# A change to a kernel

A Trainium2 kernel in raw Bass. Each change is traced through the code before it is run; then its result is given, and at the end why.

## The inputs

From the reference program:

~~~python
D_MODEL = 1024
BATCH = 1
SEQ = 1024
DEPTH = 1
PLE_DIM = 256
MIX_WIDTH = D_MODEL
POOL_WIDTH = MIX_WIDTH // 2
POOL_WINDOWS = (2, 4, 8, 16)
N_POOL_GROUPS = len(POOL_WINDOWS)
POOL_GROUP = POOL_WIDTH // N_POOL_GROUPS
HEAD_DIM = 64
ATTN_WIDTH = MIX_WIDTH - POOL_WIDTH
N_Q_HEADS = ATTN_WIDTH // HEAD_DIM
N_KV_HEADS = 2
GQA_GROUP = N_Q_HEADS // N_KV_HEADS
KV_WIDTH = N_KV_HEADS * HEAD_DIM
IN_WIDTH = POOL_WIDTH + ATTN_WIDTH + 2 * KV_WIDTH
WINDOW = 128
BLOCK = 128
D_FF = 4 * D_MODEL
LN_EPS = 1e-5
DEEPNORM_ALPHA = (2 * DEPTH) ** 0.25
DEEPNORM_BETA = (8 * DEPTH) ** -0.25
NEG_INF = -1e30
CHUNK = 64
N_PREV_CHUNKS = 8
BAND = (N_PREV_CHUNKS + 1) * CHUNK
H_A = 8
H_B = 8
W_A = H_A * HEAD_DIM
W_B = H_B * HEAD_DIM
W_MIX = W_A + W_B
W_IN = 3 * W_MIX
REL_CLIP = 128
SB_BLOCK = 128
D_FF_2 = 2816
CONV_WIDTH = 3
N_MOD = 6
EPS = 1e-6
_drawn_inputs = setup_inputs
def setup_inputs(seed=0):
    out = dict(first_inputs(seed))
    for name, value in second_inputs(seed + 1).items():
        if name != "x":
            out[name + "_2"] = value
    return out
def setup_inputs(seed=0):
    import zlib
    import numpy as np
    out = dict(_drawn_inputs(seed))
    spreads = {}
    factors = {'attn_sinks': 8.0, 'ln1_b': 2.676, 'b_ple_gate': 8.0, 'conv_b_2': 5.569}
    for name, (base, spread) in spreads.items():
        noise = np.random.default_rng([zlib.crc32(name.encode()), seed]).standard_normal(out[name].shape)
        drawn = base * np.exp(spread * noise) if base else spread * noise
        out[name] = __import__('jax').numpy.asarray(drawn.astype(out[name].dtype))
    for name, factor in factors.items():
        out[name] = (out[name] * factor).astype(out[name].dtype)
    return out
~~~

## The kernel

This version passes the check below. Parts that the changes do not touch are left out, as marked.

~~~python
import concourse.bass as bass
from concourse import mybir
from contextlib import ExitStack
F32 = mybir.dt.float32
F32R = mybir.dt.float32r
I32 = mybir.dt.int32
ALU = mybir.AluOpType
ACT = mybir.ActivationFunctionType
ds = bass.ds
P = 128
D = 1024
S = 1024
KT = D // P
RT = S // P
HB = 512
# ... lines 16 to 39 left out
def stream_table():
    table, unit, tile, chunk, loads = {}, 0, 0, 0, [0, 0]
    for name, n, units in SEGMENTS:
        rows, at = [], list(loads)
# ... lines 44 to 58 left out
SEG = stream_table()
class Chain:
    def __init__(self, eng, sem):
        self.eng, self.sem, self.base, self.n, self.at = eng, sem, 0, 0, None
    def enter(self, i, per):
        self.base += self.n
        self.at, self.per, self.n = i, per, 0
    def leave(self, times):
        assert self.n == self.per, (self.n, self.per)
        self.base, self.at, self.n = self.base + times * self.per, None, 0
# ... lines 69 to 75 left out
def build(nc, x, p, w_in, w_pool, pool_scale, attn_sinks, w_out, ln1_g, ln1_b, w_ff1, w_ff2,
# ... lines 77 to 83 left out
    with ctx:
        ctx.enter_context(nc.allow_non_contiguous_dma("per-feature vectors go to partitions"))
        def sem(name):
            return ctx.enter_context(nc.semaphore(name))
# ... lines 88 to 94 left out
        KB = 1024
# ... lines 96 to 99 left out
        R_S = region(20 * KB)
        R_W = region(10 * KB)
# ... lines 102 to 132 left out
        st_hi = place("st_hi", [P, 2, 10, P], F32R, R_S)
        st_lo = place("st_lo", [P, 2, 10, P], F32R, R_S + 10 * KB)
        raw = place("raw", [P, 2, 10 * P], F32, R_W)
# ... lines 136 to 192 left out
        ident_r = small("ident_r", [P, P], F32R)
        drop_r = small("drop_r", [P, P], F32R)
# ... lines 195 to 227 left out
        pd = ctx.enter_context(nc.psum_tensor("pd", [P, 2, 2 * HB], F32))
# ... lines 229 to 232 left out
        raw_in = [sem("raw_in0"), sem("raw_in1")]
        split_hi = sem("split_hi")
        w_ready = sem("w_ready")
# ... lines 236 to 324 left out
        b_s = sem("b_s")
        b_keep = sem("b_keep")
        b_stick = sem("b_stick")
# ... lines 328 to 346 left out
            return {"h1": 0, "h2": 8}[name]
        TILE = {n: SEG[n]["tile"] for n in SEG}
        CH = {n: SEG[n]["chunk"] for n in SEG}
        UN = {n: SEG[n]["unit"] for n in SEG}
        T_FF, T_UP = TILE["ffa"], TILE["upa"]
        NC2 = SEG["up"]["n"]
        order = [s_[0] for s_ in SEGMENTS]
        TPJ, n_ = {}, 0
# ... lines 355 to 361 stand in the diff
            hh, qt, c = BSTEPS[z % NB]
            nt = qt - 3 if c else min(qt + 1, 4)
            return z // NB, hh, qt, c, nt, 0 if c else qt + 1 - nt
        def half_of(z):
            pair, hh, qt = stick_step(z)[:3]
            return pair * 4 + qt // 4 * 2 + hh
        def half_ended(z):
            return half_of(z) if 0 <= z < NS and stick_step(z)[2:4] in ((3, 0), (7, 1)) else None
        JOBS1 = [("Q", 0), ("Q", 1)]
        JOBS2 = [("V", 0), ("V", 1), ("Q", 0), ("Q", 1), ("K", 0), ("K", 1), ("T", 0), ("T", 1)]
        NJ1, NJ2, NL2 = len(JOBS1), len(JOBS2), 6
        def job_plan(jobs, before, steps, total):
            work = [(e, kind, half, k) for e, (kind, half) in enumerate(jobs) if kind != "T" for k in range(KT)]
            parts = [[] for _ in range(total)]
            rest = work[before:]
            for g, w in enumerate(rest):
                parts[g * steps // len(rest)].append(w)
            for e, (kind, half) in enumerate(jobs):
                if kind == "T":
                    parts[total - 2 + half].append((e, kind, half, KT - 1))
# ... lines 382 to 389 left out
        PLAN_B = job_plan(JOBS2, 0, 21, NB)
        ALONE = [("V", 0), ("Q", 0), ("V", 1), ("Q", 1), ("K", 0), ("K", 1), ("T", 0), ("T", 1)]
# ... lines 392 to 394 left out
        def ended(part):
            return [(e, kind, half) for e, kind, half, k in part if k == KT - 1]
        def unit_of(name, i, c):
            seg = SEG[name]
            u, slot, load, t = seg["rows"][c]
            def val(per, base):
                return base if i is None else i * per + base
            if u == "M":
                j = sum(r_[0] == "M" for r_ in seg["rows"][:c])
                hi, lo = mv_hi[:, j % 4, :], mv_lo[:, j % 4, :]
                free = (m_rows, val(8, 8 * CH[name])) if j == 0 else None
                if name == "out2":
                    hi, lo = (w0_hi[:, j, :], w0_lo[:, j, :]) if j < 4 else (w1_hi[:, j - 4, :], w1_lo[:, j - 4, :])
                    free = (c0_done, 16) if j >= 4 else None
            else:
                T = TILE[name] + t
                nk = 10 if name == "gate" else 8
                hi = st_hi[:, T % 2, 0:nk, :].rearrange("p k n -> p (k n)")
                lo = st_lo[:, T % 2, 0:nk, :].rearrange("p k n -> p (k n)")
                free = (tile_done, val(seg["tiles"], T - 1))
                if (name, c) == ("in2a", 1):
                    hi, lo = (w_[:, :, :].rearrange("p k n -> p (k n)") for w_ in (wq_hi, wq_lo))
# ... lines 417 to 422 stand in the diff
        @block.sync
        def _(sp):
            w_in_t = w_in.rearrange("(k p) n -> p k n", p=P)
            ff1_t = w_ff1.rearrange("(k p) n -> p k n", p=P)
            gate_t = w_ple_gate.rearrange("(k p) n -> p k n", p=P)
            ple_t = w_ple.rearrange("(k p) n -> p k n", p=P)
            in2_t = w_in2.rearrange("(k p) n -> p k n", p=P)
            up_t = w_up.rearrange("(k p) n -> p k n", p=P)
            def raw_k(slot, a, b):
                return raw[:, slot, a * P:b * P].rearrange("p (k n) -> p k n", n=P)
            def room(name, i, c):
                g = UN[name] + c
                if i is None:
                    if g >= 2:
                        sp.wait_ge(w_ready, g - 1)
                else:
                    sp.wait_ge(w_ready, i * SEG[name]["units"] + (g - 1))
            for c, (u, slot, _, _) in enumerate(SEG["in"]["rows"]):
# ... lines 441 to 444 left out
                if c < 6:
                    col = c * P if c < 4 else 1024 + (c - 4) * P
                    sp.dma_start(raw_k(slot, 0, 8), w_in_t[:, :, col:col + P]).then_inc(raw_in[slot], 16)
                else:
                    for hh in range(2):
                        col = 512 + 64 * (c - 6) + 256 * hh
                        sp.dma_start(raw_k(slot, 0, 8)[:, :, 64 * hh:64 * hh + 64],
                                     w_in_t[:, :, col:col + 64]).then_inc(raw_in[slot], 16)
# ... lines 453 to 462 left out
            def out_unit(c):
                room("out", None, c)
                slot = SEG["out"]["rows"][c][1]
                if c < 4:
                    sp.dma_start(raw[:, slot, 0:D], w_out[c * P:(c + 1) * P, :]).then_inc(raw_in[slot], 16)
                else:
                    for hh in range(2):
                        at = HB + 64 * (c - 4) + 256 * hh
                        sp.dma_start(raw[64 * hh:64 * hh + 64, slot, 0:D], w_out[at:at + 64, :])\
                            .then_inc(raw_in[slot], 16)
# ... lines 473 to 482 left out
            def ff_units(name, i, i0):
                m, t = 0, 0 if name == "ffa" else 3
                for c, (u, slot, _, _) in enumerate(SEG[name]["rows"]):
                    room(name, None if isinstance(i, int) else i, c)
                    sp.sem_inc(loads, 1)
                    if u == "S":
                        sp.dma_start(raw_k(slot, 0, 8), ff1_t[:, :, ds((i * 4 + (4 * i0 + t)) * P, P)])\
                            .then_inc(raw_in[slot], 16)
                        t += 1
                    else:
                        sp.dma_start(raw[:, slot, 0:D], w_ff2[ds((i * 4 + (4 * i0 + m)) * P, P), :])\
                            .then_inc(raw_in[slot], 16)
# ... lines 495 to 499 left out
            with sp.Fori(0, SEG["gate"]["n"]) as i:
                for c, (u, slot, _, _) in enumerate(SEG["gate"]["rows"]):
                    room("gate", i, c)
                    sp.dma_start(raw_k(slot, 0, 8), gate_t[:, :, ds((i * 2 + c) * P, P)]).then_inc(raw_in[slot], 16)
                    sp.dma_start(raw_k(slot, 8, 10), ple_t[:, :, ds((i * 2 + c) * P, P)]).then_inc(raw_in[slot], 16)
            def in2_load(name, base, i, c):
                _, slot, _, _ = SEG[name]["rows"][c]
                room(name, i, c)
                at = (base + (c + 2) % 3 * 512) // P + c // 3
                sp.dma_start(raw_k(slot, 0, 8), in2_t[:, :, ds((i * 2 + at) * P, P)]).then_inc(raw_in[slot], 16)
# ... lines 510 to 519 left out
            for c, (u, slot, _, _) in enumerate(SEG["out2"]["rows"]):
                if c == 4:
                    sp.wait_ge(b_pv, 3 * NB)
                    sp.dma_start(rows3[:, :, :], x_mid.rearrange("(r p) n -> p r n", p=P)).then_inc(mid_in, 16)
                room("out2", None, c)
                sp.dma_start(raw[:, slot, 0:D], w_out2[c * P:(c + 1) * P, :]).then_inc(raw_in[slot], 16)
            def up_load(name, i, c, base, t, m):
                _, slot, _, _ = SEG[name]["rows"][c]
# ... lines 528 to 530 left out
                if m is None:
                    col = (at * 4 + (base + t // 2 + (t % 2) * (DFF2 // P))) * P
                    sp.dma_start(raw_k(slot, 0, 8), up_t[:, :, ds(col, P)]).then_inc(raw_in[slot], 16)
                else:
                    sp.dma_start(raw[:, slot, 0:D], w_down[ds((at * 4 + (base + m)) * P, P), :])\
                        .then_inc(raw_in[slot], 16)
# ... lines 537 to 555 left out
        def _(pool):
            def split(name, i, c):
                seg = SEG[name]
                u, slot, load, t = seg["rows"][c]
                g, size = UN[name] + c, 8 * P
                at = 0 if i is None else i
                def val(per, base):
                    return base if i is None else at * per + base
                pool.wait_ge(raw_in[slot], val(seg["per"][slot], load))
                if u == "M":
                    m = sum(r_[0] == "M" for r_ in seg["rows"][:c])
                    j, ch = m % 4, CH[name] + m // 4
                    if name == "out" and m == 0:
                        pool.wait_ge(s_done, 48)
                    if name == "out" and m >= 4:
                        if m == 4:
                            pool.wait_ge(pv_done, 64)
                        hi, lo = mw_hi[:, j, :], mw_lo[:, j, :]
                    else:
                        if j == 0 and ch > 0:
                            pool.wait_ge(m_rows, val(8, 8 * ch))
                        hi, lo = mv_hi[:, j, :], mv_lo[:, j, :]
                else:
                    T = TILE[name] + t
                    if name == "in2a" and (i, c) == (0, 2):
                        pool.wait_ge(tile_done, TILE["in2a"])
                        pool.wait_ge(ple_done, KT)
                    elif name in ("in2a", "in2b"):
                        w = T - TILE["in2a"] - 2
                        pool.wait_ge(jb_done, val(2 * NJ2, 4 * NJ1 + NJ2 * (w // 3) + 2 * (w % 3) + 2))
                    elif name == "in" and T >= 8:
                        pool.wait_ge(jb_done, NJ1 * (T - 7))
                    elif i is not None or T >= 2:
                        pool.wait_ge(tile_done, val(seg["tiles"], T - 1))
                    at_slot = (T + 1) % 2 if name in ("in2a", "in2b") else T % 2
                    hi = st_hi[:, at_slot, 0:size // P, :].rearrange("p k n -> p (k n)")
                    lo = st_lo[:, at_slot, 0:size // P, :].rearrange("p k n -> p (k n)")
                src = raw[:, slot, 0:size]
                nk = size // P
                pool.tensor_tensor(hi.rearrange("p (k n) -> p k n", n=P), src.rearrange("p (k n) -> p k n", n=P),
                                   ones[:, :].unsqueeze(1).to_broadcast([P, nk, P]), ALU.mult).then_inc(split_hi, 1)
                pool.wait_ge(split_hi, val(seg["units"], g + 1))
                pool.tensor_tensor(lo, src, hi.bitcast(F32), ALU.subtract).then_inc(w_ready, 1)
# ... lines 599 to 620 left out
            split("in", None, 0)
            split("in", None, 1)
# ... lines 623 to 630 left out
            pool.affine_select(out=bias1[:, :, :], in_=bias1[:, :, :], compare_op=ALU.is_gt, fill=-BIG,
                               base=0, pattern=[[0, 8], [1, 2 * P]], channel_multiplier=-1).then_inc(consts, 1)
            for name in ("in", "out"):
                for c in range(2 if name == "in" else 0, SEG[name]["units"]):
                    split(name, None, c)
            for c in range(2):
                split("ffa", None, c)
            pool.wait_ge(w_ready, UN["in2a"] + 2)
# ... lines 639 to 647 stand in the diff
            def passes(out_ap, a_hi, a_lo, b_hi, b_lo, start, stop, check=False):
                pe.matmul(out_ap, a_hi, b_hi, start=start, stop=False, skip_group_check=check)
                pe.matmul(out_ap, a_hi, b_lo, start=False, stop=False, skip_group_check=check)
                return pe.matmul(out_ap, a_lo, b_hi, start=False, stop=stop, skip_group_check=check)
            def transposes(name, src, kts, halves=(0, 1)):
                for half in halves:
                    for n, kt in enumerate(kts):
                        job = TPJ[name] + half * len(kts) + n
                        if job >= 4:
                            pe.wait_ge(tp_lo, job - 3)
                        for r in range(4):
                            last = pe.transpose(pt[:, job % 4, r * P:(r + 1) * P],
                                                src[:, half * 4 + r, kt * P:(kt + 1) * P], ident[:, :])
                        last.then_inc(tp_done, 1)
            def turn_job(name, half, n):
                job, src = TPJ[name] + 8 * half + n, rows3 if name == "m2" else acc
                kt = block_of(name, n)
                pe.wait_ge(tp_lo, job - 3)
                for r in range(4):
                    last = pe.transpose(pt[:, job % 4, r * P:(r + 1) * P],
                                        src[:, half * 4 + r, kt * P:(kt + 1) * P], ident[:, :])
# ... lines 669 to 690 left out
            def first_tiles(name, unit, ch):
                pe.wait_ge(w_ready, unit + 2)
# ... lines 693 to 714 left out
            def tile(i, per_u, u, per_t, t, rows=None, halves=None):
                pe.wait_ge(w_ready, i * per_u + (u + 1))
                if not isinstance(i, int) or t + per_t * i >= 2:
                    pe.wait_ge(t_free, i * per_t + (t - 1))
                if rows is not None:
                    pe.wait_ge(m_free, i * 8 + rows)
# ... lines 721 to 738 left out
            pe.wait_ge(w_ready, 1)
# ... lines 740 to 773 left out
            def jobs1(j, part):
                for e, _, half, k in part:
                    if k == 0:
                        if half == 0:
                            pe.wait_ge(w_ready, 7 + j)
# ... lines 779 to 783 left out
            def jobs2(i, q, part):
                for e, kind, half, k in part:
                    if k == 0 or kind == "T":
                        if kind != "T" and half == 0:
                            pe.wait_ge(w_ready, i * 6 + (UN["in2a"] + 3 * q + e // 2 + 1))
# ... lines 789 to 802 left out
            def soft_pair(W, prob, pT_hi, pT_lo, kv, st, i, per, pair, qk_ready, v_ready, before, beside):
                (q_hi, q_lo), (k_hi, k_lo), v = kv["q"], kv["k"], kv["v"]
                def scores(s):
                    hh, qt = s // 8, s % 8
                    n = min(qt, W - 1) + 1
                    k0 = (qt - n + 1) * P
# ... lines 809 to 827 left out
                def outputs(s):
                    hh, qt = s // 8, s % 8
                    n = min(qt, W - 1) + 1
                    if s == 0:
                        v_ready()
                        if st or pair:
                            pe.wait_ge(o_done, i * 2 + pair)
                    if s == 8:
                        pe.wait_ge(o_head, i * 2 + (pair + 1))
# ... lines 837 to 869 left out
            def scores1(g):
                j, hh, qt, n = step1(g)
# ... lines 872 to 876 left out
                b, k0 = slice(64 * hh, 64 * hh + 64), (qt + 1 - n) * P
                passes(pd[:, 1, g % 2 * HB:g % 2 * HB + n * P], q_hi[b, qt * P:(qt + 1) * P],
                       q_lo[b, qt * P:(qt + 1) * P], k_hi[b, k0:k0 + n * P],
                       k_lo[b, k0:k0 + n * P], True, True, True).then_inc(s_done, 1)
# ... lines 881 to 895 left out
            def outputs1(g):
                j, hh, qt, _ = step1(g)
# ... lines 898 to 902 left out
                if qt in (1, 4) and f:
                    pe.wait_ge(o_evac, 2 * f - (qt == 1))
# ... lines 905 to 930 left out
            def out_chunks(ch, u, hi, lo, name, tiles, second=None):
                for c in range(2):
                    pe.wait_ge(w_ready, u + 4 * c + 4)
# ... lines 934 to 972 left out
            def ff_chunk(i, last=False):
                for j in (2, 3):
                    chunk_tile("ff", i, j, 4, 4, T_FF, 8 * CH["ff"] if j < 3 else None)
                if not last:
                    chunk_tile("ff", i, 4, 4, 4, T_FF)
                    pe.wait_ge(x_used, i * 4 + (T_FF + 4))
                    pe.wait_ge(w_ready, i * 8 + (UN["ff"] + 4))
# ... lines 980 to 985 left out
                else:
                    def waits(r):
                        pe.wait_ge(t_free, i * 4 + (T_FF + 4 - r))
                        pe.wait_ge(m_free, i * 8 + (8 * CH["ff"] + r - 1))
                        if r:
                            pe.wait_ge(x_used, i * 4 + (T_FF + 3))
                            pe.wait_ge(w_ready, UN["ffb"] + 4)
# ... lines 993 to 1005 left out
            def gate_tile(c):
                slot = c % 2
                pe.wait_ge(w_ready, UN["gate"] + c + 1)
                pe.wait_ge(t_free, TILE["gate"] + c - 1)
# ... lines 1010 to 1017 left out
            def ple_tile(c):
                if c >= 2:
                    pe.wait_ge(ple_free, c)
                pe.wait_ge(w_ready, UN["gate"] + c + 1)
# ... lines 1022 to 1065 left out
            pe.wait_ge(t_free, TILE["gate"] + 7)
# ... lines 1067 to 1072 left out
            pe.wait_ge(w_ready, UN["in2a"] + 2)
            for half in range(2):
                if half:
                    pe.wait_ge(t_free, TILE["in2a"])
# ... lines 1077 to 1082 left out
            pe.wait_ge(w_ready, UN["in2a"] + 3)
# ... lines 1084 to 1087 left out
            for half in range(2):
                pe.wait_ge(jb_lo, 4 * NJ1 + 3 + half)
                for r in range(4):
                    last = pe.transpose(pd[:, 0, half * HB + r * P:half * HB + (r + 1) * P],
# ... lines 1092 to 1102 left out
                    last.then_inc(bias_mm, 1)
            def split_up_to(i, pp, n):
                pe.wait_ge(jb_lo, i * (2 * NL2) + (4 * NJ1 + NL2 * pp + n))
            with pe.Fori(0, 2) as i:
                for pp in range(2):
                    def before():
                        jobs2(i, pp + 1, PLAN_A[0])
                        bias_flip(i, pp)
# ... lines 1111 to 1131 stand in the diff
                if z >= 2:
                    pe.wait_ge(b_ws, z - 1)
                for j in range(nt):
                    last = pe.transpose(pt[:, 2 + z % 2, j * P:(j + 1) * P], stick[:, z % 3, j * P:(j + 1) * P],
                                        ident[:, :])
                last.then_inc(b_t, 1)
            def outputs3(z):
                pair, hh, qt, c, nt, kt0 = stick_step(z)
                v = att2[pair % 2]["v"]
                if z % NB == 0:
                    pe.wait_ge(jb_lo, 4 * NJ1 + NL2 * (5 + pair))
                    if pair == 0:
                        pe.wait_ge(o_done, 8)
                if qt % 4 == c == 0 and half_of(z) >= 2:
                    pe.wait_ge(o_rows, half_of(z) - 1)
                pe.wait_ge(b_ws, z + 1)
                o = pt[:, hh, (qt % 4) * P:(qt % 4 + 1) * P]
                for j in range(nt):
                    pe.matmul(o.rearrange("p (a b) -> p a b", b=64), wt_hi[:, z % 2, j * P:(j + 1) * P],
                              v[:, kt0 + j, :, hh, :], start=j == c == 0, stop=False, skip_group_check=True)
                    last = pe.matmul(o[:, 0:64], wt_lo[:, z % 2, j * P:(j + 1) * P], v[:, kt0 + j, 0, hh, :],
                                     start=False, stop=j == nt - 1 and (c == 1 or qt < 4), skip_group_check=True)
# ... lines 1154 to 1158 left out
            def turn_mixed(b, bank):
                if b < 8:
                    half, src = b // 4, rows2[:, :, b % 4 * P:(b % 4 + 1) * P]
                else:
                    half, src = b // 4 - 2, rows2[:, :, HB + b % 4 * P:HB + (b % 4 + 1) * P]
# ... lines 1164 to 1166 left out
            def first_half_row(n):
                r, h = n // 2, n % 2
                if n == 0:
                    pe.wait_ge(w_ready, UN["out2"] + 4)
# ... lines 1171 to 1173 left out
                for j in range(4):
                    last = passes(pd[:, 0, h * HB:(h + 1) * HB], actT_hi[:, j, r * P:(r + 1) * P],
# ... lines 1176 to 1178 left out
            def beside3(s):
                if s == 72:
                    pe.wait_ge(jb_lo, 4 * NJ1 + NL2 * 8)
                    pe.wait_ge(diag_rdy, 1)
                    spread_gate(0, pd[:, 0, :])
                elif 73 <= s < 77:
                    for b in range(2 * (s - 73), 2 * (s - 72)):
# ... lines 1186 to 1189 left out
                        turn_mixed(b, pd[:, 0, b % 2 * HB:(b % 2 + 1) * HB])
                elif 77 <= s < 93:
                    first_half_row(s - 77)
                elif 93 <= s < 97:
                    b = s - 85
                    if b == 8:
                        pe.wait_ge(o_rows, 14)
                        pe.wait_ge(c0_free, 16)
                    elif b >= 10:
                        pe.wait_ge(tp_lo, TPJ["o2"] + b - 1)
# ... lines 1200 to 1213 stand in the diff
                row(r, 0, CH["out2"] + 1, actT_hi, actT_lo, 4, 4, (w1_hi, w1_lo))
            pe.sem_inc(m_rows, 8)
            pe.sem_inc(tile_done, 24)
            pe.wait_ge(m_free, 8 * CH["out2"] + 8)
            pe.wait_ge(w_ready, UN["out2"] + 8)
            pe.wait_ge(tp_lo, TPJ["o2"] + 12)
            second_row(0)
            second_row(1)
            pe.wait_ge(o_rows, 16)
            for b in range(12, 16):
# ... lines 1224 to 1234 left out
            def up_chunk(i, name, nh, first, last=False):
                at = 0 if i is None else i
                per = 0 if i is None else 8
# ... lines 1238 to 1240 left out
                if not last:
                    pe.wait_ge(x_used, at * per + ready)
                    pe.wait_ge(w_ready, at * SEG[name]["units"] + (UN[name] + nh))
# ... lines 1244 to 1247 left out
                else:
                    def waits(r):
                        pe.wait_ge(t_free, ready - r)
                        pe.wait_ge(m_free, 8 * CH[name] + r - 1)
                        if r:
                            pe.wait_ge(x_used, ready - 2)
                            pe.wait_ge(w_ready, UN[name] + nh)
# ... lines 1255 to 1263 left out
        def _(act):
# ... lines 1265 to 1272 left out
            def tp_plain(name, n, hi_of):
                for b in n:
                    job = TPJ[name] + b
                    act.wait_ge(tp_done, job + 1)
                    act.activation(hi_of(b), pt[:, job % 4, :], ACT.Copy).then_inc(tp_hi, 1)
# ... lines 1278 to 1287 left out
            def to_actT(nk, k0=0):
                def f(b):
                    half, kt = b // nk, b % nk
                    return actT_hi[:, k0 + kt, half * HB:(half + 1) * HB]
                return f
            def tile_out(i, per, t, buf, func=ACT.Copy, **kw):
                act.wait_ge(tile_done, i * per + (t + 1))
                if not isinstance(i, int) or t + per * i >= 2:
                    act.wait_ge(x_used, i * per + (t - 1))
                act.activation(buf[:, t % 2, :], pd[:, t % 2, :], func, **kw).then_inc(t_free, 1)
            tp_plain("x", range(16), to_actT(8))
            act.wait_ge(vecs, 16 * 4)
            act.activation(c_act[:, :], c_col[:, :], ACT.Sigmoid).then_inc(c_ready, 1)
            for t in range(5):
                tile_out(0, 0, t, evac_att)
                if t:
                    act.wait_ge(pool_mm, t)
# ... lines 1305 to 1310 stand in the diff
                    src = pd[:, q_slot if kind == "Q" else 0, half * HB:(half + 1) * HB]
                    cols = slice(half * HB, (half + 1) * HB)
                    if kind == "V":
                        act.activation(v_cols[:, cols], src, ACT.Copy).then_inc(jb_hi, 1)
                    elif kind == "T":
                        act.activation(kv["v"][:, 4 * half:4 * half + 4, 0, :, :],
                                       src.rearrange("p (r h c) -> p r h c", h=2, c=64), ACT.Copy).then_inc(jb_hi, 1)
                    elif kind == "Q":
                        act.activation(kv["q"][0][:, cols], src, ACT.Copy, scale=QSCALE).then_inc(jb_hi, 1)
                    else:
                        act.activation(kv["k"][0][:, cols], src, ACT.Copy).then_inc(jb_hi, 1)
            def soft_pair(prob, pT_hi, W, st, sinks, i, per, jobs):
# ... lines 1323 to 1327 left out
                def parts(s):
# ... lines 1329 to 1332 left out
                    act.activation(pT_hi[:, s % 2, 0:n], ptT[:, s_at(W, s):s_at(W, s) + n], ACT.Copy).then_inc(pt_hi_s, 1)
                def sink_exps(hh):
                    if sinks is not None:
# ... lines 1336 to 1348 left out
            def value_hi(j):
                act.wait_ge(o_evac, 4 * j + 4)
                act.activation(actT_hi[:, 4 + j, :], o1T[:, j, :], ACT.Copy).then_inc(oc_hi, 1)
            def beside1(j, s):
                if j < 3:
                    job_hi(0, NJ1 * (j + 1), att1[(j + 1) % 2], ended(PLAN1[1][s]), None)
                elif s < 8 and s % 2 == 0:
                    if s == 0:
                        act.wait_ge(jb_done, 4 * NJ1)
                    act.activation(actT_hi[:, s // 2, :], ypool[:, s // 2, :], ACT.Copy).then_inc(yp_hi, 1)
# ... lines 1359 to 1367 left out
            def parts1(g):
                qt, n = step1(g)[2:]
                f = g // 8
                act.wait_ge(pt_done, g + 1)
                if f:
                    act.wait_ge(ov_done, 7 * (f - 1) + min(qt + 1, 7))
# ... lines 1374 to 1376 left out
            def evac1(f, half):
# ... lines 1378 to 1380 left out
                act.activation(o1T[b, j, half * HB:(half + 1) * HB], pt[b, half, :], ACT.Copy).then_inc(o_evac, 1)
# ... lines 1382 to 1395 left out
            act.dma_start(row_a[:, :], spread(ln1_g, 0, D)).then_inc(gb_in, 16)
            act.dma_start(row_b[:, :], spread(ln1_b, 0, D)).then_inc(gb_in, 16)
# ... lines 1398 to 1421 left out
            def weight_hi(name, i, c):
                hi, _, src, free, landed, _ = unit_of(name, i, c)
                act.wait_ge(*landed)
                if free:
                    act.wait_ge(*free)
                act.activation(hi, src, ACT.Copy).then_inc(split_hi, 1)
# ... lines 1428 to 1460 left out
            def gate_sig(c):
                act.wait_ge(tile_done, TILE["gate"] + c + 1)
# ... lines 1463 to 1476 left out
            def back_copy(c):
                act.wait_ge(back_mm, c + 1)
                act.activation(acc[:, :, c * P:(c + 1) * P], pt[:, 2:4, :].rearrange("p a (b n) -> p (a b) n", n=P),
                               ACT.Copy).then_inc(back_cp, 1)
# ... lines 1481 to 1504 left out
            def last_sig(half):
# ... lines 1506 to 1509 left out
                else:
                    act.wait_ge(tile_done, TILE["in2a"])
                act.activation(gate_s[:, 1, c], pd[:, 1, c], ACT.Sigmoid, bias=b_gate[:, 7:8]).then_inc(sig_half, 1)
# ... lines 1513 to 1518 left out
            def last_root(half):
                act.wait_ge(sq_rows, half + 1)
                act.activation(rms[:, 4 * half:4 * half + 4], pd[:, 0, half * HB:half * HB + 4], ACT.Sqrt,
                               bias=eps[:, 1:2], scale=1.0 / D).then_inc(rms_rows, 1)
# ... lines 1523 to 1546 left out
            with act.Fori(0, 2) as i:
                for pp in range(2):
# ... lines 1549 to 1554 left out
                    for hh in range(2):
                        act.wait_ge(bias_mm, i * 4 + (2 * pp + hh + 1))
                        act.activation(bias2[:, hh, :], pt[:, 2:4, :].rearrange("p a b -> p (a b)")[:, 0:NA],
                                       ACT.Copy).then_inc(bias_cp, 1)
                    soft_pair(prob2, pT2_hi, WA, 64 + 16 * pp, None, i, 32, lambda s: jobs(PLAN_A[1][s]))
            def signs(z):
                n = stick_step(z)[4] * P
                x = pd[:, 1, z % 2 * HB:z % 2 * HB + n]
                act.wait_ge(b_s, z + 1)
# ... lines 1564 to 1568 left out
                act.activation(stick[:, z % 3, 0:n], x, ACT.Sigmoid).then_inc(b_stick, 1)
            def turned_hi(z):
# ... lines 1571 to 1574 left out
                act.activation(wt_hi[:, z % 2, 0:n], pt[:, 2 + z % 2, 0:n], ACT.Copy).then_inc(b_wh, 1)
# ... lines 1576 to 1579 left out
            def mixed_hi(b, bank):
                job, half, kt = TPJ["o2"] + b, b // 4 % 2, b // 8 * 4 + b % 4
                act.wait_ge(tp_done, job + 1)
                act.activation(actT_hi[:, kt, half * HB:(half + 1) * HB], bank, ACT.Copy).then_inc(tp_hi, 1)
            def mix_weight_hi(c):
                hi, _, src, free, landed, _ = unit_of("out2", None, c)
                act.wait_ge(*landed)
                if free:
                    act.wait_ge(*free)
                act.activation(hi, src, ACT.Copy, scale=gab[:, c:c + 1]).then_inc(split_hi, 1)
            def beside3(s):
# ... lines 1591 to 1595 left out
                if s == 73:
                    act.wait_ge(bc_mm, 1)
                    act.wait_ge(oa_sq, 8)
                    act.activation(mix_gate[:, :], pd[:, 0, :], ACT.Copy).then_inc(gb_rows, 1)
                if 70 <= s < 74:
                    mix_weight_hi(s - 70)
                if 74 <= s < 78:
                    for b in range(2 * (s - 74), 2 * (s - 73)):
                        mixed_hi(b, pd[:, 0, b % 2 * HB:(b % 2 + 1) * HB])
                if 93 <= s < 97:
                    mix_weight_hi(s - 89)
                if 94 <= s < 98:
                    mixed_hi(s - 86, pd[:, 0, s % 2 * HB:(s % 2 + 1) * HB])
            act.wait_ge(o_done, 8)
            for s in range(NS + 6):
                if s < NS:
                    signs(s)
                if 3 <= s < NS + 3:
                    turned_hi(s - 3)
# ... lines 1615 to 1620 stand in the diff
                    out_rows, o = rows3_of(g)
                    act.wait_ge(b_pv, s - 4)
                    act.activation(out_rows, o[:, :, 0:64], ACT.Copy).then_inc(o_cp, 1)
            act.sem_inc(t_free, 24)
            def ob_square(r):
                act.activation(evac[:, 0, 0:HB], rows2[:, r, HB:D], ACT.Square, accum_out=ssq[:, 8 + r:9 + r])\
                    .then_inc(ob_sq, 1)
            def ob_root(half):
                c = slice(8 + 4 * half, 12 + 4 * half)
                act.wait_ge(ob_sq, 4 * half + 4)
                act.activation(rms[:, c], ssq[:, c], ACT.Sqrt, bias=eps[:, 1:2], scale=1.0 / HB).then_inc(ob_rms, 1)
            def m2_square(r):
# ... lines 1633 to 1635 left out
                act.activation(rms[:, r:r + 1], ssq[:, r:r + 1], ACT.Sqrt, bias=eps[:, 1:2], scale=1.0 / D)\
                    .then_inc(m2_rms, 1)
            def m2_scale(r):
                act.wait_ge(m2_rinv, r + 1)
                act.activation(rows3[:, r, :], acc[:, r, :], ACT.Copy, scale=rsq_m[:, r:r + 1]).then_inc(m2_row, 1)
# ... lines 1641 to 1659 left out
            act.activation(row_b[:, :], pt[:, 0:2, :].rearrange("p a b -> p (a b)"), ACT.Copy).then_inc(gb_rows, 1)
# ... lines 1661 to 1694 left out
            act.dma_start(row_g[:, :], spread(final_g_2, 0, D)).then_inc(g_in, 16)
# ... lines 1696 to 1703 left out
        def _(dve):
            ch = Chain(dve, vchain)
            link = ch.link
            def split(hi, lo, src, sem_):
                link(dve.tensor_copy(hi, src))
                dve.tensor_tensor(lo, src, hi.bitcast(F32), ALU.subtract).then_inc(sem_, 1)
# ... lines 1710 to 1720 left out
            def T(t_, nk, k0=0):
                return lambda b: t_[:, k0 + b % nk, (b // nk) * HB:(b // nk + 1) * HB]
            tp_lo_plain("x", range(16), T(actT_hi, 8), T(actT_lo, 8))
            dve.wait_ge(vecs, 16 * 4)
            split(pwr_hi[:, :, :], pwr_lo[:, :, :], pw[:, :, :], pw_split)
            dve.wait_ge(c_ready, 1)
            dve.tensor_tensor(c_act[:, :], c_act[:, :], c_col[:, :], ALU.mult).then_inc(ada_used, 2)
            for g in range(4):
# ... lines 1729 to 1732 left out
                src, w = u, 1
                for step in range(g + 1):
                    dst = sums[:, step % 2, :]
                    link(dve.tensor_copy(dst[:, 0:w], src[:, 0:w]))
                    link(dve.tensor_tensor(dst[:, w:S], src[:, w:S], src[:, 0:S - w], ALU.add))
                    src, w = dst, 2 * w
                link(dve.tensor_tensor(src[:, 0:w], src[:, 0:w], wcount[:, 0:w], ALU.mult))
                link(dve.tensor_tensor(src[:, 0:w], src[:, 0:w], u[:, 0:w], ALU.subtract))
                link(dve.scalar_tensor_tensor(out=src[:, w:S], in0=src[:, w:S], scalar=1.0 / w, in1=u[:, w:S],
                                              op0=ALU.mult, op1=ALU.subtract))
                dve.sem_inc(x_used, 1)
                if g:
                    dve.wait_ge(pool_mm, g)
                split(d_hi[:, :], d_lo[:, :], src, d_ready)
            dve.wait_ge(t_free, 5)
            split(att1[0]["k"][0][:, :], att1[0]["k"][1][:, :], evac_att[:, 0, :], x_used)
# ... lines 1749 to 1754 stand in the diff
                        continue
                    dve.wait_ge(jb_hi, i * (2 * NJ2) + (n + e + 1))
                    src = pd[:, q_slot if kind == "Q" else 0, half * HB:(half + 1) * HB]
                    cols = slice(half * HB, (half + 1) * HB)
                    if kind == "Q":
                        hi, lo = kv["q"]
                        dve.scalar_tensor_tensor(out=lo[:, cols], in0=src, scalar=QSCALE, in1=hi[:, cols].bitcast(F32),
                                                 op0=ALU.mult, op1=ALU.subtract).then_inc(jb_lo, 1)
                    elif kind == "K":
                        hi, lo = kv["k"]
                        dve.tensor_tensor(lo[:, cols], src, hi[:, cols].bitcast(F32), ALU.subtract).then_inc(jb_lo, 1)
                    else:
                        v = kv["v"][:, 4 * half:4 * half + 4, :, :, :]
                        dve.tensor_tensor(v[:, :, 1, :, :], src.rearrange("p (r h c) -> p r h c", h=2, c=64),
                                          v[:, :, 0, :, :].bitcast(F32), ALU.subtract).then_inc(jb_lo, 1)
            def soft_pair(prob, pT_hi, pT_lo, W, bias_ap, st, sinks, o_out, i, per, jobs):
                def top(s):
# ... lines 1772 to 1776 left out
                    link(dve.tensor_tensor_reduce(out=prob[:, s % 2, 0:n], in0=pd[:, 1, s_at(W, s):s_at(W, s) + n],
# ... lines 1778 to 1787 left out
                def low(s):
                    n = (min(s % 8, W - 1) + 1) * P
                    dve.wait_ge(pt_hi_s, i * per + (st + s + 1))
                    dve.tensor_tensor(pT_lo[:, s % 2, 0:n], ptT[:, s_at(W, s):s_at(W, s) + n], pT_hi[:, s % 2, 0:n].bitcast(F32),
                                      ALU.subtract).then_inc(pt_lo_s, 1)
# ... lines 1793 to 1818 left out
            def value_lo(j):
                dve.wait_ge(oc_hi, j + 1)
                dve.tensor_tensor(actT_lo[:, 4 + j, :], o1T[:, j, :], actT_hi[:, 4 + j, :].bitcast(F32),
                                  ALU.subtract).then_inc(oc_lo, 1)
            def beside1(j, s):
                if j < 3:
                    job_lo(0, NJ1 * (j + 1), att1[(j + 1) % 2], ended(PLAN1[1][s]), None)
                elif s < 8 and s % 2 == 0:
                    g = s // 2
                    dve.wait_ge(yp_hi, g + 1)
                    dve.tensor_tensor(actT_lo[:, g, :], ypool[:, g, :], actT_hi[:, g, :].bitcast(F32),
                                      ALU.subtract).then_inc(yp_lo, 1)
                elif s in (8, 10, 12):
                    value_lo((s - 8) // 2)
            def top1(g):
                j, hh, qt, n = step1(g)
# ... lines 1835 to 1852 left out
            def low1(g):
                qt, n = step1(g)[2:]
                dve.wait_ge(pt_hi_s, g + 1)
                c0 = (2 * qt + 1 - n) * P
                dve.tensor_tensor(pT1_lo[:, c0:c0 + n * P], pt[:, 2 + g % 2, 0:n * P],
                                  pT1_hi[:, c0:c0 + n * P].bitcast(F32), ALU.subtract).then_inc(pt_lo_s, 1)
# ... lines 1859 to 1884 left out
            def turned_lo(name, bs):
                for b in bs:
                    job, kt = TPJ[name] + b, b % 8
                    c = slice(b // 8 * HB, (b // 8 + 1) * HB)
                    if b % 2:
                        odd[0] += 1
                        dve.wait_ge(tp_odd, odd[0])
                        dve.tensor_tensor(actT_lo[:, kt, c], turned_f[:, b % 4, :], actT_hi[:, kt, c].bitcast(F32),
                                          ALU.subtract).then_inc(tp_lo, 1)
# ... lines 1894 to 1931 left out
            def weight_lo(name, i, c):
                hi, lo, src, _, _, n = unit_of(name, i, c)
                dve.wait_ge(split_hi, n)
                dve.tensor_tensor(lo, src, hi.bitcast(F32), ALU.subtract).then_inc(w_ready, 1)
# ... lines 1936 to 1992 left out
            def gate_sum(c):
                dve.wait_ge(t_free, TILE["gate"] + c + 1)
# ... lines 1995 to 2074 left out
            def tails(z):
                pair, hh, qt, c, nt, kt0 = stick_step(z)
# ... lines 2077 to 2082 left out
                dve.wait_ge(b_stick, z + 1)
                dve.tensor_tensor(w, w, tail[:, f % 2, c1 - n + 1:c1 + 1], ALU.mult).then_inc(b_w, 1)
            def turned_lo3(z):
                n = stick_step(z)[4] * P
                dve.wait_ge(b_wh, z + 1)
                dve.tensor_tensor(wt_lo[:, z % 2, 0:n], pt[:, 2 + z % 2, 0:n], wt_hi[:, z % 2, 0:n].bitcast(F32),
                                  ALU.subtract).then_inc(b_ws, 1)
# ... lines 2090 to 2105 left out
            def mix_weight_lo(c):
                hi, lo, src, _, _, n = unit_of("out2", None, c)
                dve.wait_ge(split_hi, n)
                dve.scalar_tensor_tensor(out=lo, in0=src, scalar=gab[:, c:c + 1], in1=hi.bitcast(F32),
                                         op0=ALU.mult, op1=ALU.subtract).then_inc(w_ready, 1)
# ... lines 2111 to 2120 left out
            def beside3(s):
# ... lines 2122 to 2131 left out
                if 74 <= s < 78:
                    for b in range(2 * (s - 74), 2 * (s - 73)):
                        mixed_lo(b, pd[:, 0, b % 2 * HB:(b % 2 + 1) * HB])
# ... lines 2135 to 2139 left out
                    mix_weight_lo(s - 89)
                if 94 <= s < 98:
                    mixed_lo(s - 86, pd[:, 0, s % 2 * HB:(s % 2 + 1) * HB])
            link(dve.memset(tail[:, :, S:S + 1], 1.0))
            for s in range(NS + 7):
                if 1 <= s <= NS:
                    tails(s - 1)
                if 3 <= s < NS + 3:
                    turned_lo3(s - 3)
# ... lines 2149 to 2154 stand in the diff
                    out_rows, o = rows3_of(g)
                    dve.wait_ge(o_cp, g + 1)
                    dve.tensor_tensor(out_rows, out_rows, o[:, :, 64:P], ALU.add).then_inc(o_rows, 1)
            dve.sem_inc(x_used, 24)
            dve.sem_inc(m_free, 8)
            def gated_row(r, row_gate, gt, mf, sem_wait):
                sem_wait()
                dve.wait_ge(m_free, mf)
                link(dve.tensor_tensor(gt[:, :], pdr(r), row_gate[:, :], ALU.mult))
                dve.tensor_tensor(acc[:, r, :], acc[:, r, :], gt[:, :], ALU.add).then_inc(m_free, 1)
            def second_sum(r):
                done = 8 * (CH["out2"] + 1) + r
                dve.wait_ge(m_rows, done + 1)
                dve.wait_ge(m_free, done)
# ... lines 2169 to 2177 left out
            def m2_low(bs):
                for b in bs:
                    job, kt = TPJ["m2"] + b, block_of("m2", b)
                    c = slice(b // 8 * HB, (b // 8 + 1) * HB)
                    if b % 2:
                        odd[0] += 1
                        dve.wait_ge(tp_odd, odd[0])
                        dve.tensor_tensor(actT_lo[:, kt, c], turned_f[:, b % 4, :], actT_hi[:, kt, c].bitcast(F32),
                                          ALU.subtract).then_inc(tp_lo, 1)
# ... lines 2187 to 2290 left out
~~~

## The check

Each version is built for the chip and then run in the instruction-level simulator with its race detector on. The run must end, and the outputs must be finite and agree with the reference within bounds. A version can fail by a data race, a semaphore race, a deadlock, NaN or inf, wrong values, a read of memory that it has not written, or a refusal by the build. The simulator fills memory that was never written with NaN and refuses most reads of bytes that still belong to an earlier tile.

## Change 1, to the kernel above

~~~diff
--- before.py
+++ after.py
@@ -355,7 +355,7 @@
         for name, k in (("x", 16), ("h1", 16), ("h2", 16), ("p", 4), ("o2", 16), ("m2", 16)):
             TPJ[name] = n_
             n_ += k
-        BSTEPS = [(hh, qt, c) for qt in range(8) for hh in range(2) for c in range(1 + (qt > 3))]
+        BSTEPS = [(hh, qt, c) for qt in range(8) for c in range(1 + (qt > 3)) for hh in range(2)]
         NB = len(BSTEPS)
         NS = 4 * NB
         def stick_step(z):
@@ -417,6 +417,14 @@
                     free = None
             return (hi, lo, raw[:, slot, 0:10 * P if name == "gate" else D], free, (raw_in[slot], val(seg["per"][slot], load)),
                     val(seg["units"], UN[name] + c + 1))
+        def stick_unit(u):
+            slot, at = (UN["in2a"] + u) % 2, (TILE["in2a"] + u + 1) % 2
+            hi, lo = (w_[:, at, 0:8, :].rearrange("p k n -> p (k n)") for w_ in (st_hi, st_lo))
+            landed = SEG["in2a"]["rows"][u % 6][2] + u // 6 * 48
+            return hi, lo, raw[:, slot, 0:D], (raw_in[slot], landed), UN["in2a"] + u + 1
+        def next_unit(q, e):
+            u = {1: 3 * q + 2, 3: 3 * q + 3, 5: 3 * q + 4}[e]
+            return u if 17 <= u < 24 else None
         def block_of(name, n):
             return (n + 4) % 8 if name == "m2" else n % 8
         block = ctx.enter_context(nc.Block())
@@ -639,9 +647,8 @@
             for i in range(SEG["in2a"]["n"]):
                 for c in range(2 if i == 0 else 0, SEG["in2a"]["units"]):
                     split("in2a", i, c)
-            with pool.Fori(0, SEG["in2b"]["n"]) as i:
-                for c in range(SEG["in2b"]["units"]):
-                    split("in2b", i, c)
+            for c in range(5):
+                split("in2b", 0, c)
         @block.tensor
         def _(pe):
             pe.wait_ge(base_consts, 1)
@@ -1111,21 +1118,26 @@
                     soft_pair(WA, prob2, pT2_hi, pT2_lo, att2[pp], 64 + 16 * pp, i, 32, 4 + pp,
                               lambda: split_up_to(i, pp, 4), lambda: split_up_to(i, pp, 6),
                               before, lambda s: jobs2(i, pp + 1, PLAN_A[1][s]))
-            def scores3(z):
-                pair, hh, qt, c, nt, kt0 = stick_step(z)
+            def scores3(z0):
+                pair, _, qt, c, nt, kt0 = stick_step(z0)
                 (q_hi, q_lo), (k_hi, k_lo) = att2[pair % 2]["q"], att2[pair % 2]["k"]
-                if z >= 2:
-                    pe.wait_ge(b_stick, z - 1)
-                if z % NB == 0:
+                if z0:
+                    pe.wait_ge(b_stick, z0)
+                if z0 % NB == 0:
                     pe.wait_ge(jb_lo, 4 * NJ1 + NL2 * (4 + pair) + 4)
-                b, k0 = slice(64 * hh, 64 * hh + 64), kt0 * P
-                o = pd[:, 1, z % 2 * HB:z % 2 * HB + nt * P]
-                last = passes(o, q_hi[b, qt * P:(qt + 1) * P], q_lo[b, qt * P:(qt + 1) * P],
-                              k_hi[b, k0:k0 + nt * P], k_lo[b, k0:k0 + nt * P], True, c == 1, True)
+                k0 = kt0 * P
+                o = [pd[:, 1, hh * HB:hh * HB + nt * P] for hh in range(2)]
+                for n, (q, k) in enumerate(((q_hi, k_hi), (q_hi, k_lo), (q_lo, k_hi))):
+                    for hh in range(2):
+                        b = slice(64 * hh, 64 * hh + 64)
+                        last = pe.matmul(o[hh], q[b, qt * P:(qt + 1) * P], k[b, k0:k0 + nt * P], start=n == 0,
+                                         stop=n == 2 and c == 1, skip_group_check=True)
+                        if n == 2 and c == 1:
+                            last.then_inc(b_s, 1)
                 if c == 0:
-                    last = pe.matmul(o[:, (nt - 1) * P:nt * P], ident_r[:, :], drop_r[:, :], start=False, stop=True,
-                                     skip_group_check=True)
-                last.then_inc(b_s, 1)
+                    for hh in range(2):
+                        pe.matmul(o[hh][:, (nt - 1) * P:nt * P], ident_r[:, :], drop_r[:, :], start=False, stop=True,
+                                  skip_group_check=True).then_inc(b_s, 1)
             def turn3(z):
                 nt = stick_step(z)[4]
                 pe.wait_ge(b_w, z + 1)
@@ -1200,14 +1212,14 @@
                     turn_mixed(b, pd[:, 0, b % 2 * HB:(b % 2 + 1) * HB])
             scores3(0)
             for s in range(NS + 4):
-                if s + 1 < NS:
-                    scores3(s + 1)
                 if s >= 4:
                     outputs3(s - 4)
                 if s < 3 * NB:
                     jobs2(0, 5 + s // NB, PLAN_B[1][s % NB])
                 else:
                     beside3(s)
+                if s and s % 2 == 0 and s < NS:
+                    scores3(s)
                 if 2 <= s < NS + 2:
                     turn3(s - 2)
             def second_row(r):
@@ -1305,6 +1317,15 @@
                     act.activation(ypool[:, t - 1, :], pt[:, 0:2, :].rearrange("p a b -> p (a b)"), ACT.Copy,
                                    scale=pscale[:, t - 1:t]).then_inc(pool_out, 1)
             tile_out(0, 0, 5, evac_att)
+            def stick_weight_hi(ends, q):
+                for e, kind, half in ends:
+                    u = next_unit(q, e) if kind != "T" and half else None
+                    if u is not None:
+                        hi, _, src, landed, _ = stick_unit(u)
+                        act.wait_ge(*landed)
+                        if u == 17:
+                            act.wait_ge(w_ready, UN["in2a"] + 17)
+                        act.activation(hi, src, ACT.Copy).then_inc(split_hi, 1)
             def job_hi(i, n, kv, ends, q, q_slot=0):
                 for e, kind, half in ends:
                     act.wait_ge(jb_done, i * (2 * NJ2) + (n + e + 1))
@@ -1615,6 +1636,7 @@
                 if 1 <= s <= 3 * NB:
                     job_hi(0, 4 * NJ1 + NJ2 * (5 + (s - 1) // NB), att2[((s - 1) // NB + 1) % 2],
                            ended(PLAN_B[1][(s - 1) % NB]), 5 + (s - 1) // NB)
+                    stick_weight_hi(ended(PLAN_B[1][(s - 1) % NB]), 5 + (s - 1) // NB)
                 beside3(s)
                 g = half_ended(s - 5)
                 if g is not None:
@@ -1749,6 +1771,13 @@
             dve.wait_ge(v_done, 1)
             split(att1[0]["v"][:, :, 0, :, :], att1[0]["v"][:, :, 1, :, :],
                   ptT.rearrange("p (r h c) -> p r h c", h=2, c=64), x_used)
+            def stick_weight_lo(ends, q):
+                for e, kind, half in ends:
+                    u = next_unit(q, e) if kind != "T" and half else None
+                    if u is not None:
+                        hi, lo, src, _, n = stick_unit(u)
+                        dve.wait_ge(split_hi, n)
+                        dve.tensor_tensor(lo, src, hi.bitcast(F32), ALU.subtract).then_inc(w_ready, 1)
             def job_lo(i, n, kv, ends, q, q_slot=0):
                 for e, kind, half in ends:
                     if kind == "V":
@@ -2149,6 +2178,7 @@
                 if 1 <= s <= 3 * NB:
                     job_lo(0, 4 * NJ1 + NJ2 * (5 + (s - 1) // NB), att2[((s - 1) // NB + 1) % 2],
                            ended(PLAN_B[1][(s - 1) % NB]), 5 + (s - 1) // NB)
+                    stick_weight_lo(ended(PLAN_B[1][(s - 1) % NB]), 5 + (s - 1) // NB)
                 beside3(s)
                 g = half_ended(s - 6)
                 if g is not None:
~~~

### Trace

1. The diff in order.
- `BSTEPS`: `c` becomes outer and `hh` inner, so the order of steps for qt > 3 changes.
- `stick_unit`, `next_unit`: new, touching `st_hi`/`st_lo`, `raw`, `raw_in`.
- Pool: the in2b loop shrinks to five unrolled splits.
- `scores3`: two steps per call, into pd banks [1, 0:512] and [1, 512:1024]. It waits on `b_stick` and increments `b_s` twice.
- PE loop: `scores3(s+1)` before `outputs3` becomes `scores3(s)` for even s, after `outputs3` and the jobs.
- ACT and DVE: `stick_weight_hi` and `stick_weight_lo`, called after `job_hi` and `job_lo`.

2. Step numbering. For qt 0..3 there are two steps each (z = 0..7). For qt 4..7 there are four each (z = 8..23). So NB = 24 and NS = 96. z = 6 is (hh 0, qt 3, c 0), z = 7 is (1, 3, 0), z = 8 is (0, 4, 0), z = 9 is (1, 4, 0), z = 10 is (0, 4, 1) and z = 11 is (1, 4, 1). The last steps are z = 22 (0, 7, 1) and z = 23 (1, 7, 1). `half_ended` fires at 6, 7, 22 and 23; before the change it fired at 6, 7, 21 and 23. The halves still end in the order 0, 1, 2, 3, so `o_cp` waits `g + 1` keep their meaning.

3. Are the paired scores safe in PSUM? Each half of pd[:, 1, :] is 512 fp32, one 2 KiB bank. The hh 0 operands lie on partitions 0..63 and the hh 1 operands on 64..127, which are different row tiles. The Trainium skill, page "PSUM — Partial Sum Buffer", says two row tiles must not write one bank at once; here `o[0]` and `o[1]` are different banks. Both groups use `start` on `n == 0` only, each clearing its own bank. `drop_r` is then a full-row matmul with start False into the same bank, as in the earlier form, and matmuls complete in program order. The operands are F32R in SBUF, as before.

4. Is the pair free to be overwritten? `scores3(z0)` waits `b_stick >= z0`, so the sigmoids of steps z0-2 and z0-1 have both been read out of the two banks. The first call has z0 = 0 and no such wait, like the earlier z < 2. Increments of `b_s` per pair are two, in order hh 0 then hh 1, so `signs(z)` waiting `b_s >= z + 1` reads its own bank `z % 2`, which equals hh because every z0 is even and `hh` is innermost.

5. The first PE trips. `scores3(0)` before the loop brings `b_s` to 2. At s = 2, `scores3(2)` brings it to 4. At s = 10 it reaches 12, covering steps 10 and 11. Step 12 is scored only at s = 12, after `outputs3(8)` and `jobs2`. Earlier code issued `scores3(12)` at s = 11 and `scores3(13)` at the top of s = 12. The lookahead is therefore gone on even steps. Does anything in `outputs3` depend on work that follows `signs(12)`?

6. `outputs3(8)` at s = 12: hh 0, qt 4, c 0, so `qt % 4 == c == 0` holds and `half_of(8)` = 0 + 1*2 + 0 = 2. It executes `pe.wait_ge(o_rows, 1)`. All halves together give 16 increments, matching the later `pe.wait_ge(o_rows, 16)`, so the count starts from 0 and value 1 means half 0.

7. Where half 0 is added. On DVE, `g = half_ended(s - 6)` gives half 0 for s - 6 = 6, so s = 12. That increment stands at the end of DVE iteration 12, after `tails(11)`, `turned_lo3(9)` and `job_lo`. `tails(11)` needs step 11, which is scored. Its `o_cp >= 1` comes from ACT iteration 11 (`half_ended(6)`), with `b_pv >= 7` from `outputs3(6)` at PE s = 10. That part is reachable.

8. `turned_lo3(9)` executes `dve.wait_ge(b_wh, 10)`. The tenth `b_wh` is from `turned_hi(9)`, which ACT issues at s = 12 by `turned_hi(s - 3)`. In the same ACT iteration `signs(s)` stands first: `signs(12)` executes `act.wait_ge(b_s, 13)`.

9. `b_s` stands at 12 (step 5). The thirteenth comes from `scores3(12)`, placed in PE iteration 12 after `outputs3(8)`. That gives PE `o_rows >= 1` → DVE iteration 12 → `b_wh >= 10` → ACT iteration 12 → `b_s >= 13` → PE after the same `o_rows` wait. Each queue is in order for its waits, so no later instruction can slip ahead. The printed waits close the ring.

10. Did the earlier order have this ring? There `scores3(12)` ran at PE s = 11, so `signs(12)` could pass, then `turned_hi(9)`, then DVE iteration 12, then `o_rows` 1. The ring is new with the moved call. It would recur at z = 24: `outputs3(24)` at s = 28 needs `o_rows >= 3`, half 2 now ends at z = 22, so DVE s = 28, needing `turned_hi(25)` behind `signs(28)`, needing `scores3(28)`.

11. Weight units. Pool's printed splits end at u = 16 (in2a has 12 units if its n is 2, plus 5), and `next_unit` covers 17..23. Job pair e = 0, 1 consumes unit 3q, and its successor in the same slot is 3q + 2, as `next_unit` states; e = 3 gives 3q + 3 and e = 5 gives 3q + 4, both two units later. Unit 17 waits `w_ready >= UN + 17`, so ACT's `split_hi` increment follows all of pool's. Each stick split reads `raw`, guarded by `raw_in`. `job_hi` has already waited `jb_done` for that e, so the stationary slot is free. The load rows behind `landed` are in left-out lines.

12. `tails` uses `tail[:, f % 2, ...]` across c = 0 and c = 1 steps, and now hh alternates between them. The lines defining f and the carry are left out, so nothing is concluded from them.

13. Weighing. The ring in steps 6 to 9 depends on no timing and is met at z = 8 of the first pair, before any output of this phase could be compared. No race shown in the printed lines comes earlier. The forecast is that PE, ACT and DVE stop with `o_rows` at 0, `b_s` at 12 and `b_wh` at 9.

Verdict before the run: it deadlocks (chance of passing: 3 in 100).

### Result

The version deadlocked.

~~~text
DeadlockException: Deadlock detected!
simulate(): machine quiescent with 8 timeline(s) still parked — deadlock:
  Core 0: PE waits for DVE, DVE waits for ACT, ACT waits for PE.
  The program has branches, so an instruction said to be still to come may never run.
  Core 0: PE is stuck at I-6058 (EventSemaphore, just before kernel.py:1162): o_rows (Sem113) is 0 and must be >= 1. DVE I-15189 (TensorTensor, kernel.py:2187) would add 1, but comes 1 instruction after I-15187, where DVE is stuck; 15 more instructions would add to it.
  Core 0: DVE is stuck at I-15187 (TensorTensor, kernel.py:2117): b_wh (Sem207) is 9 and must be >= 10. ACT I-11602 (Activation, kernel.py:1596) would add 1, but comes 4 instructions after I-11596, where ACT is stuck; 86 more instructions would add to it.
  Core 0: ACT is stuck at I-11596 (EventSemaphore, just before kernel.py:1587): b_s (Sem202) is 12 and must be >= 13. PE I-6080 (Matmult, kernel.py:1139) would add 1, but comes 21 instructions after I-6058, where PE is stuck; 83 more instructions would add to it.
  Core 0: PL is stuck at I-16941 (EventSemaphore, just after kernel.py:606): barrier_Pool_Activation_PE_DVE_SP_gather (Sem96) is 0 and must be >= 4. ACT I-16932 (Drain, just after kernel.py:1723) would add 1, but comes 721 instructions after I-11596, where ACT is stuck; 3 more instructions would add to it.
  ... the rest is left out
~~~

## Trying a fix

Steps 6 to 10 found this ring: PE waits for `o_rows` 1, DVE for `b_wh` 10, ACT for `b_s` 13, as reported. `scores3(12)` must precede `outputs3(8)`; the paired call therefore moves to the head of even iterations, which also covers `scores3(28)`.

~~~diff
--- before.py
+++ after.py
@@ -1213,4 +1213,6 @@
             scores3(0)
             for s in range(NS + 4):
+                if s and s % 2 == 0 and s < NS:
+                    scores3(s)
                 if s >= 4:
                     outputs3(s - 4)
@@ -1219,6 +1221,4 @@
                 else:
                     beside3(s)
-                if s and s % 2 == 0 and s < NS:
-                    scores3(s)
                 if 2 <= s < NS + 2:
                     turn3(s - 2)
~~~

At s = 12 the pair needs only `b_stick` 12 and raises `b_s` to 14, so ACT passes `signs(12)` and DVE can reach `o_rows` 1. Odd iterations need only `signs(s)`, already scored. The wait matches the old one at the top of the iteration. Remaining risk: the left-out `tails` lines, whose f must keep the two heads apart, and the new weight units, whose printed counts agree. Chance of passing: 82 in 100.

The patched version passed the check.

The run confirms that the moved pair cures the ring and that the check met no second fault behind it. It covers the start at z = 24, the remaining weight units and the left-out `tails` lines in the simulator only; the patched version was not run on a chip. Pairing and weight units stay. Given up is the place behind `outputs3` and the jobs: on even steps those now queue behind the pair's `b_stick` wait.

## Why change 1 failed

The rule is in the code: an increment placed behind a wait on its own queue cannot help to meet that wait through other engines. Before the change, `scores3(s + 1)` stood ahead of the outputs and kept one step scored in advance. A chip would hang too. The Trainium skill's page on debugging hangs lists unsatisfiable semaphore waits as a cause, and the PE reorder window moves only LDWEIGHTS.

The trace in hindsight. The forecast was right, by the real cause; steps 5 to 9 decided it. The recurrence in step 10 at z = 24 also recounts correctly (`o_rows >= 3`, half 2 ending at z = 22, `b_s >= 29`), though the failing run stopped before it. Step 11 rested partly on left-out load rows. By `PLAN_B`, unit 17 falls in iteration 7 of ACT and DVE, and both reached iteration 12, so its waits were met; the patched version ran the later units as well. Step 12 rightly left `tails` open. The patched version keeps that order of steps, and its pass supports it in the simulator only.

To carry over. When a producer call in a software-pipelined loop is moved later or batched in pairs, recount for each iteration whether its increments still precede every wait on that queue that other engines answer only after consuming them; include rare waits such as those at the start of a half.
